# A change to a kernel

A Trainium2 kernel in raw Bass. Each change is traced through the code before it is run; then its result is given, and at the end why.

## The inputs

From the reference program:

~~~python
D_MODEL = 1024
BATCH = 1
SEQ = 256
DEPTH = 2
CHUNK = 64
N_MIXERS = 2
N_ATTN_LAYERS = (DEPTH + 1) // 2
N_REC_LAYERS = DEPTH // 2
N_HEADS = 16
HEAD_DIM = D_MODEL // N_HEADS
LEFT_CHUNKS = 8
BAND_CHUNKS = LEFT_CHUNKS + 1
BAND = BAND_CHUNKS * CHUNK
MAX_REL_DIST = 128
N_REL = 2 * MAX_REL_DIST + 1
NEG_INF = -1e30
D_RNN = D_MODEL
N_RG_BLOCKS = 8
RG_BLOCK = D_RNN // N_RG_BLOCKS
CONV_WIDTH = 4
RG_C = 8.0
D_FF = 4 * D_MODEL
RMS_EPS = 1e-6
N_A = DEPTH // 2
N_B = DEPTH - N_A
PLE_DIM = 256
RWKV_HEAD = 64
RWKV_HEADS = D_MODEL // RWKV_HEAD
DECAY_LORA = 64
ICLR_LORA = 64
GN_EPS = 64e-5
DIFF_HEAD = 64
DIFF_HEADS = D_MODEL // (2 * DIFF_HEAD)
ROPE_DIMS = DIFF_HEAD // 4
ROPE_THETA = 500000.0
Q_BLOCK = 128
NORM_EPS = 1e-6
SUBLN_EPS = 1e-5
_drawn_inputs = setup_inputs
def setup_inputs(seed=0):
    out = dict(first_inputs(seed))
    for name, value in second_inputs(seed + 1).items():
        if name != "x":
            out[name + "_2"] = value
    return out
def setup_inputs(seed=0):
    import zlib
    import numpy as np
    out = dict(_drawn_inputs(seed))
    spreads = {}
    factors = {'rec_b_ga': 8.0,
     'rec_b_gx': 8.0,
     'norm_post_2': 3.445,
     'a_lnx_g_2': 4.387,
     'a_lnx_b_2': 3.594,
     'kv_norm_2': 4.99,
     'b_subln_2': 6.981,
     'ple_norm_2': 3.707}
    for name, (base, spread) in spreads.items():
        noise = np.random.default_rng([zlib.crc32(name.encode()), seed]).standard_normal(out[name].shape)
        drawn = base * np.exp(spread * noise) if base else spread * noise
        out[name] = jnp.asarray(drawn.astype(out[name].dtype))
    for name, factor in factors.items():
        out[name] = (out[name] * factor).astype(out[name].dtype)
    return out
~~~

## The kernel

This version passes the check below. Parts that the changes do not touch are left out, as marked.

~~~python
from contextlib import ExitStack
import numpy as np
import concourse.bass as bass
from concourse import mybir
ALU = mybir.AluOpType
ACT = mybir.ActivationFunctionType
F32 = mybir.dt.float32
F32R = mybir.dt.float32r
AX = mybir.AxisListType
P = 128
SEQ, D = 256, 1024
NT, KT = SEQ // P, D // P
# ... lines 13 to 18 left out
W_RKVG, W_OUT_A, W_PLE0, W_KVQG, W_OUT_B, W_PLE1, W_TILES = 47, 55, 57, 60, 68, 70, 73
# ... lines 20 to 66 left out
def build(nc, x, xT, w, cols, rows, consts, relt, lora1, lora2, pT, lam, out):
    with ExitStack() as ctx:
# ... lines 69 to 84 left out
        psum = ctx.enter_context(nc.psum_tensor("psum", [P, 8, HALF], F32))
# ... lines 86 to 89 left out
        def c8(name):
            return col[:, COLS.index(name), :]
# ... lines 92 to 97 left out
        def view(off, *dims):
            n = int(np.prod(dims))
            assert off + n <= ARENA, (off, dims)
            return shaped(arena[:, off:off + n], dims)
# ... lines 102 to 112 left out
        def read(v):
            return v.bitcast(F32)
# ... lines 115 to 121 left out
        S = 2048
# ... lines 123 to 125 left out
        high_made, low_made, piece_used = sem("high_made"), sem("low_made"), sem("piece_used")
# ... lines 127 to 135 left out
        tp_filled = sem("tp_filled")
        tp_act, tp_dve = sem("tp_act"), sem("tp_dve")
# ... lines 138 to 144 left out
        BANK_OF, ACT_BANKS, DVE_BANKS, PREVIOUS, _last = [], [0], [0], [], {}
# ... lines 146 to 154 left out
        def bank_out(eng, g):
            if ACT_BANKS[g + 1]:
                eng.wait_ge(tp_act, ACT_BANKS[g + 1])
            if DVE_BANKS[g + 1]:
                eng.wait_ge(tp_dve, DVE_BANKS[g + 1])
        def hold_clock(bank, n, square=None):
            sq = ident if square is None else square
            for _ in range(n):
                nc.tensor.matmul(psum[:, bank, 0:P], sq, sq, start=True, stop=True)
        def pe_transposes(pe, inst, src, ready=None, blocks=range(4)):
            for b in blocks:
# ... lines 166 to 174 left out
                ins.then_inc(tp_filled, 1)
        def pe_transposes_of_tile(pe, inst, src, t, ready=None):
            for b in range(4):
                if ready is not None:
                    ready(b)
                g = 4 * inst + b
                if t == 0 and PREVIOUS[g] is not None:
                    bank_out(pe, PREVIOUS[g])
                for j in range(2):
                    ins = nc.tensor.transpose(psum[:, BANK_OF[g], (2 * j + t) * P:(2 * j + t + 1) * P],
                                              src[:, t, (2 * b + j) * P:(2 * b + j + 1) * P], ident)
                if t == 1:
                    ins.then_inc(tp_filled, 1)
        def pe_token_transposes(pe, inst, src, t, ready):
            for q in range(2):
                g = 4 * inst + 2 * t + q
                ready(2 * t + q)
                if PREVIOUS[g] is not None:
                    bank_out(pe, PREVIOUS[g])
                for j in range(4):
                    ins = nc.tensor.transpose(psum[:, BANK_OF[g], j * P:(j + 1) * P], src[:, t, (4 * q + j) * P:(4 * q + j + 1) * P],
                                              ident)
                ins.then_inc(tp_filled, 1)
# ... lines 198 to 200 left out
        def token_filling(g):
            return psum[:, BANK_OF[g], :].rearrange("p (j n) -> p j n", j=4)
        def token_high(act, inst, blocks):
            for b in blocks:
                g = 4 * inst + b
                act.wait_ge(tp_filled, g + 1)
                nc.scalar.copy(XH[token_block(g)], token_filling(g)).then_inc(tp_act, 1)
        def token_low(dve, inst, blocks):
            for b in blocks:
                g = 4 * inst + b
                dve.wait_ge(tp_act, ACT_BANKS[g + 1])
                nc.vector.tensor_tensor(XL[token_block(g)], token_filling(g), read(XH[token_block(g)]),
                                        ALU.subtract).then_inc(tp_dve, 1)
        def pe_transpose_pair(pe, inst, i, src, b):
            g = 4 * inst + i
            if PREVIOUS[g] is not None:
                bank_out(pe, PREVIOUS[g])
# ... lines 218 to 221 left out
            ins.then_inc(tp_filled, 1)
        def evacuate_pair(eng, inst, i, dst, b):
            g = 4 * inst + i
            eng.wait_ge(tp_filled, g + 1)
            dd = dst[:, 2 * b:2 * b + 2, :]
            if i % 2 == 0:
                nc.scalar.copy(dd, filling(g)).then_inc(tp_act, 1)
            else:
                nc.vector.tensor_copy(dd, filling(g)).then_inc(tp_dve, 1)
        def filling(g):
            return psum[:, BANK_OF[g], :].rearrange("p (j t) -> p j t", j=2)
        def evacuate(eng, inst, b, dst, gain=None):
            g = 4 * inst + b
            eng.wait_ge(tp_filled, g + 1)
            on_act = b % 2 == 0
            assert on_act == (eng is engines["act"])
            if gain is None:
                dd = dst[:, 2 * b:2 * b + 2, :]
                ins = nc.scalar.copy(dd, filling(g)) if on_act else nc.vector.tensor_copy(dd, filling(g))
            else:
                for j in range(2):
                    k = 2 * b + j
                    if on_act:
                        ins = nc.scalar.activation(dst[:, k, :], filling(g)[:, j, :], ACT.Copy, scale=gain[:, k:k + 1])
                    else:
                        ins = nc.vector.tensor_scalar(dst[:, k, :], filling(g)[:, j, :], gain[:, k:k + 1], None, ALU.mult)
            ins.then_inc(tp_act if on_act else tp_dve, 1)
        def evacuate_high(act, inst, *pairs, between=None, blocks=range(4)):
            for b in blocks:
                g = 4 * inst + b
                act.wait_ge(tp_filled, g + 1)
                for dst, gain in pairs:
                    if gain is None:
                        ins = nc.scalar.copy(dst[:, 2 * b:2 * b + 2, :], filling(g))
                    else:
                        for j in range(2):
                            k = 2 * b + j
                            ins = nc.scalar.activation(dst[:, k, :], filling(g)[:, j, :], ACT.Copy, scale=gain[:, k:k + 1])
                ins.then_inc(tp_act, 1)
                if between is not None:
                    between(b)
        def evacuate_low(dve, inst, *triples, blocks=range(4)):
            for b in blocks:
                g = 4 * inst + b
                dve.wait_ge(tp_act, ACT_BANKS[g + 1])
                for hi, dst, gain in triples:
                    if gain is None:
                        u = slice(2 * b, 2 * b + 2)
                        ins = nc.vector.tensor_tensor(dst[:, u, :], filling(g), read(hi[:, u, :]), ALU.subtract)
                    else:
                        for j in range(2):
                            k = 2 * b + j
                            ins = nc.vector.scalar_tensor_tensor(out=dst[:, k, :], in0=filling(g)[:, j, :],
                                                                 scalar=gain[:, k:k + 1], in1=read(hi[:, k, :]),
                                                                 op0=ALU.mult, op1=ALU.subtract)
                ins.then_inc(tp_dve, 1)
        def evacuated(eng, inst):
            bank_out(eng, 4 * inst + 3)
# ... lines 280 to 310 left out
        gate_act, ge_ready = sem("gate_act"), sem("ge_ready")
# ... lines 312 to 316 left out
        gate_pass, h_token, xb_high_made, xb_low_made = (sem(n) for n in ("gate_pass", "h_token", "xb_high_made", "xb_low_made"))
        out_pass, h_post = sem("out_pass"), sem("h_post")
        tail_sq, tail_var, tail_root = sem("tail_sq"), sem("tail_var"), sem("tail_root")
        qn, kn, vn = (view(i * S, NT, D) for i in (0, 1, 2))
        qT, kT = view(3 * S, KT, SEQ), view(4 * S, KT, SEQ)
        ones = view(0, P)
        on = view(5 * S, NT, D)
# ... lines 324 to 328 left out
        XH, XL, XBH, XBL = (shaped(place_r(name, at * S, S), (KT, SEQ)) for name, at in
                            (("x_high", 10), ("x_low", 11), ("xb_high", 6), ("xb_low", 7)))
        xT2, xTb2 = (XH, XL), (XBH, XBL)
        table_spot = little(1)
        def junk_at(i):
            return view((5 if i < 6 else 8) * S, NT, D)
# ... lines 335 to 346 left out
        def used_piece(eng, m):
            eng.wait_ge(piece_used, m + 1)
        def used(eng, n):
            used_piece(eng, 4 * n + 3)
        def piece_ready(pe, m):
            if m in PLAIN_PIECES:
                pe.wait_ge(piece_landed[m % RING], 16 * (m // RING + 1))
            else:
                pe.wait_ge(low_made, SPLITS[m] + 1)
                if m == 0:
                    pe.wait_ge(first_low, 1)
        def parts(lhs, rhs):
            return ((lhs[0], rhs[0]), (lhs[0], rhs[1]), (lhs[1], rhs[0]))
        def transposed(pe, inst):
            return lambda i: bank_out(pe, 4 * inst + i)
        def pe_piece(pe, n, i, bank, lhs):
            m = 4 * n + i
            for t in range(NT):
                tt = slice(t * P, (t + 1) * P)
                for j in range(2):
                    k = 2 * i + j
                    if n in PLAIN:
                        pairs = ((lhs[:, k, tt], raw(m, 2, HALF)[:, j, :]),)
                    else:
                        pairs = parts([x_[:, k, tt] for x_ in lhs], (high(m, 2, HALF)[:, j, :], low(m, 2, HALF)[:, j, :]))
# ... lines 372 to 374 left out
            ins.then_inc(piece_used, 1)
        def pe_piece_of_tile(pe, n, i, bank, lhs, t):
            m = 4 * n + i
            tt = slice(t * P, (t + 1) * P)
            for j in range(2):
                k = 2 * i + j
                pairs = parts([x_[:, k, tt] for x_ in lhs], (high(m, 2, HALF)[:, j, :], low(m, 2, HALF)[:, j, :]))
                for q, (a, b) in enumerate(pairs):
                    ins = nc.tensor.matmul(psum[:, bank + t, :], a, b, start=(k == 0 and q == 0), stop=(k == KT - 1 and q == 2))
            return ins
        def pe_chunk(pe, n, c, lhs, banks_free, ready=None):
            for i in range(4):
                piece_ready(pe, 4 * n + i)
                if ready is not None:
                    ready(i)
# ... lines 390 to 392 left out
        def pe_linear(pe, first, chunks, lhs, banks_free=None, ready=None):
            for c in range(chunks):
                pe_chunk(pe, first + c, c, lhs, banks_free, ready if c == 0 else None)
        def pe_feature_tile(pe, m, out, ready=None):
            piece_ready(pe, m)
            for k in range(KT):
                if ready is not None and k % 2 == 0:
                    ready(k // 2)
                for q, (a, b) in enumerate(parts((high(m, KT, P)[:, k, :], low(m, KT, P)[:, k, :]), [x_[:, k, :] for x_ in xT2])):
                    ins = nc.tensor.matmul(out, a, b, start=(k == 0 and q == 0), stop=(k == KT - 1 and q == 2))
            ins.then_inc(piece_used, 1)
        xn = view(0, NT, D)
# ... lines 405 to 410 left out
        vN, kap, bet, kN = (view(i * S, NT, D) for i in (0, 1, 2, 3))
        Pd, Pi, Pp, aN, rN = (view(i * S, NT, D) for i in (4, 5, 6, 7, 8))
        gN, tmp1, tmp2, sg = view(S, NT, D), view(0, NT, D), view(10 * S, NT, D), view(11 * S, NT, D)
# ... lines 414 to 421 left out
        xn5 = view(4 * S, NT, D)
        lora2_sb = view(8 * S, D)
# ... lines 424 to 432 left out
        XX = [view(WORK + 4096 * b + 3584, GR, HD) for b in range(2)]
        HF = KT // 2
        Sg = [[None] + [view(at + 256 * g, HF, 64) for g in range(3)] for at in (WORK + 8192, WORK)]
        stmp = [view(at + 768, HF, 64) for at in (WORK + 8192, WORK)]
        STATE_BANK, YS_BANKS = [3, 4], [(3, 7), (5, 6)]
        xg = view(9 * S, KT, SEQ)
        bonus_v = row[:, 0:2, :]
        bon = little(32).rearrange("p (t h) -> p t h", t=NT)
        pc = little(32).rearrange("p (f g) -> p f g", f=KT)
        nrm = [[little(16).rearrange("p (t h) -> p t h", t=NT) for _ in range(2)] for _ in range(2)]
# ... lines 443 to 449 stand in the diff
        mixture = {"k": xm[0], "w": view(4 * S, KT, SEQ), "a": view(5 * S, KT, SEQ), "v": xm[0], "r": xm[1], "g": xg}
        hg = view(7 * S, NT, D)
        tss = [little(4).rearrange("p (c t) -> p c t", c=2) for _ in range(3)]
        def of_tile(a, i, n, t):
            return a[:, 2 * i:2 * i + 2 * n].rearrange("p (i t) -> p i t", t=NT)[:, :, t]
        def part_added(m, t, c):
            return (h_ready, 2 * m + 2) if (t, c) == (1, 1) else (h_tile0, 3 * m + 2 * t + c + 1)
        DVE_AT = {s_: i for i, s_ in enumerate(["x0", "x1", 1, 2, 3, 4, 5, 6, 7, 8, 9, 10, 11])}
        ACT_AT = {s_: i for i, s_ in enumerate([2, 3, 4, 6, 8, 10, 11])}
        PE_AT = {s_: i for i, s_ in enumerate(["x0", "x1"] + list(range(1, 12)))}
# ... lines 460 to 470 left out
        kD, vD, qD, gD = (view(i * S, NT, D) for i in (0, 1, 2, 3))
        kDT, qDT, oD, oD2 = view(4 * S, KT, SEQ), view(5 * S, KT, SEQ), view(6 * S, NT, D), view(7 * S, NT, D)
# ... lines 473 to 479 left out
        KVQG_BANK = [0, 2, 0, 2, 0, 0, 0, 0]
        KVQG_X = [xTb2, xT2, xTb2, xTb2, xT2, xTb2, xT2, xT2]
# ... lines 482 to 498 left out
        def project_act(act, c):
            dst, half = QKV[c]
            used(act, W_QKV + c)
            nc.scalar.activation(dst[:, 0, half * HALF:(half + 1) * HALF], psum[:, QKV_BANK[c], :], ACT.Copy,
                                 scale=rstd[:, 0:1]).then_inc(qkv_act, 1)
# ... lines 504 to 551 left out
        def mlp_dve(dve, settle, m, i):
            for c in range(8):
                for b in range(2):
# ... lines 555 to 562 left out
                    nc.vector.tensor_tensor(zl[:, c % 2, u, :], zz[:, u, :], read(zh[:, c % 2, u, :]),
                                            ALU.subtract).then_inc(z_low, 1)
# ... lines 565 to 583 left out
        def mlp_pe(pe, m, inst):
            for kind, c in mlp_order():
                for f in range(4):
# ... lines 587 to 591 left out
                    elif c < 7:
                        piece_ready(pe, w2_piece(m, c, f))
# ... lines 594 to 597 left out
                        ins.then_inc(piece_used, 1)
            for t in range(NT):
                for half in range(2):
                    for f in range(4):
                        piece_ready(pe, w2_piece(m, 7, f))
                        pe.wait_ge(z_low, 16 * m + 14 + f // 2 + 1)
                        ins = w2_product(m, 7, f, t, half)
                        if (t, half) == (1, 1):
                            ins.then_inc(piece_used, 1)
# ... lines 607 to 618 left out
        def _(sp):
# ... lines 620 to 636 left out
            else:
                for t in range(NT):
                    sp.wait_ge(h_token, 4 + 2 * t + 2)
# ... lines 640 to 642 left out
        def _(pool):
            made = [0]
            def low_until(until):
                for m in range(made[0], until):
                    if m not in PLAIN_PIECES:
                        pool.wait_ge(high_made, SPLITS[m] + 1)
                        cuts = 1 if m // 4 in MLP_TILES else 2
                        if m == 0:
                            nc.gpsimd.tensor_tensor(low(0)[:, :HALF], raw(0)[:, :HALF], read(high(0))[:, :HALF],
                                                    ALU.subtract).then_inc(low_made, 1)
                            continue
                        for cut in range(cuts):
                            part = slice(cut * PIECE // cuts, (cut + 1) * PIECE // cuts)
                            ins = nc.gpsimd.tensor_tensor(low(m)[:, part], raw(m)[:, part], read(high(m))[:, part], ALU.subtract)
                        ins.then_inc(low_made, 1)
                made[0] = until
            def load_row(r):
                pool.dma_start(row[:, r % 5, :], bass.AP(rows.tensor, r * D, [[0, P], [1, D]])).then_inc(row_landed[r % 5], 16)
# ... lines 661 to 715 left out
            for i in range(4):
                u = slice(2 * i, 2 * i + 2)
                pool.wait_ge(xg_high, i + 1)
                nc.gpsimd.tensor_tensor(XBL[:, u, :], xg[:, u, :], read(XBH[:, u, :]), ALU.subtract).then_inc(xg_low, 1)
# ... lines 720 to 768 left out
        def _(act):
# ... lines 770 to 798 left out
            for b in range(4):
                act.wait_ge(xt_landed[min(b, 1)], 16)
                for k in (2 * b, 2 * b + 1):
                    ins = nc.scalar.activation(XH[:, k, :], x_cols[:, k, :], ACT.Copy, scale=c8("norm_mix0")[:, k:k + 1])
# ... lines 803 to 816 left out
            evacuate_high(act, T_O, (XH, None))
            split_for(W_O + 1)
            act.wait_ge(h_ready, 1)
            evacuate_high(act, T_H1, (XH, c8("norm_mlp0")))
            moments(1)
            act.wait_ge(decay_part, 1)
            nc.scalar.activation(spt[1], spt[0], ACT.Exp, scale=-1.0).then_inc(decay_part, 1)
# ... lines 824 to 826 left out
            def square_part(n, m, t, c, src, ready, junk):
                act.wait_ge(*ready)
                hl = slice(c * HALF, (c + 1) * HALF)
                nc.scalar.activation(view(junk * S, NT, D)[:, t, hl], src[:, t, hl], ACT.Square,
# ... lines 831 to 838 left out
            evacuate_high(act, T_N2, (XH, c8("norm_mix1")))
            act.wait_ge(cb_ready, 1)
            act.wait_ge(pad_zero, 1)
            def conv_start(i):
                used_piece(act, REC_AT[f"x{2 * i + 1}"])
                for j in range(2):
                    f = 2 * i + j
                    nc.scalar.activation(xb[:, f, 3:], psum[:, i, j * SEQ:(j + 1) * SEQ], ACT.Identity, bias=c8("b_in_x")[:, f:f + 1])
                    ins = nc.scalar.activation(xc[:, f, :], psum[:, i, j * SEQ:(j + 1) * SEQ], ACT.Identity, bias=cb[:, f:f + 1],
                                               scale=c8("conv_w3")[:, f:f + 1])
                ins.then_inc(x_read, 1)
                split_until(min(REC_AT[f"x{2 * i + 1}"] + 1 + RING, 4 * W_RO))
            def gates_out(i):
                used_piece(act, REC_AT[f"g{i}"])
                for j in range(2):
                    f = 2 * i + j
                    nc.scalar.activation(rg[:, f, :], psum[:, 4 + i % 2, j * SEQ:(j + 1) * SEQ], ACT.Tanh,
                                         bias=half_ga[:, f:f + 1], scale=0.5)
                    ins = nc.scalar.activation(ig[:, f, :], psum[:, 6 + i % 2, j * SEQ:(j + 1) * SEQ], ACT.Tanh,
                                               bias=half_gx[:, f:f + 1], scale=0.5)
# ... lines 859 to 868 left out
            def decays_of(q):
                for f in range(4 * q, 4 * q + 4):
                    ins = nc.scalar.activation(aa[:, f, :], rg[:, f, :], ACT.Exp, bias=nsp8[:, f:f + 1], scale=nsp8[:, f:f + 1])
                ins.then_inc(a_ready, 1)
                for f in range(4 * q, 4 * q + 4):
                    ins = nc.scalar.activation(th[:, f, :], rg[:, f, :], ACT.Tanh, bias=sp8[:, f:f + 1], scale=sp8[:, f:f + 1])
# ... lines 875 to 884 left out
            for q in range(2):
                act.wait_ge(m2_ready, q + 1)
                nc.scalar.activation(th[:, 4 * q:4 * q + 4, :], th[:, 4 * q:4 * q + 4, :], ACT.Sqrt,
                                     scale=0.25).then_inc(m_ready, 1)
            def branch(i):
                used_piece(act, REC_AT[f"y{2 * i + 1}"])
                for j in range(2):
                    f = 2 * i + j
                    ins = nc.scalar.activation(yg[:, f, :], psum[:, i, j * SEQ:(j + 1) * SEQ], ACT.Gelu_apprx_tanh,
                                               bias=c8("b_in_y")[:, f:f + 1])
                ins.then_inc(y_read, 1)
            def og_high_part(i):
                act.wait_ge(o_ready, 5 + i)
                u = slice(2 * i, 2 * i + 2)
                nc.scalar.copy(XBH[:, u, :], og[:, u, :]).then_inc(og_high, 1)
# ... lines 900 to 914 left out
            evacuate_high(act, T_H3, (XH, c8("norm_mlp1")))
# ... lines 916 to 922 left out
            for b in ODD_EVEN(T_N5)[0]:
                evacuate(act, T_N5, b, xTs[:, :, 1:SEQ + 1], c8("norm_pre0"))
# ... lines 925 to 957 left out
            nc.scalar.activation(Pd, cum, ACT.Exp, scale=-CD).then_inc(decays, 1)
            nc.scalar.activation(Pi, cum, ACT.Exp, scale=CD).then_inc(decays, 1)
            nc.scalar.activation(Pp, Pp, ACT.Exp, scale=-CD).then_inc(decays, 1)
# ... lines 961 to 979 left out
            for pp in range(GROUPS):
                for s_, b in ORDER:
# ... lines 982 to 1003 left out
                    elif s_ == 10:
                        ins = nc.scalar.activation(WU[b][:, 0:4, :], psum[:, B + 1, :].rearrange("p (q n) -> p q n", q=4),
                                                   ACT.Copy, scale=-1.0)
# ... lines 1007 to 1012 left out
                    if pp == 1 and b == 1 and s_ in (2, 4, 6, 8):
                        u = slice(2 * (s_ // 2 - 1), 2 * (s_ // 2))
                        nc.scalar.copy(XBH[:, u, :], xg[:, u, :]).then_inc(xg_high, 1)
# ... lines 1016 to 1024 left out
            for j in range(2):
# ... lines 1026 to 1028 left out
                evacuate_high(act, T_YA, (XH, None), blocks=(2 * j, 2 * j + 1))
            split_until(4 * W_OUT_A + 8)
            def square_half(src, c, t, e):
                nc.scalar.activation(view(8 * S, NT, D)[:, t, c * HALF:(c + 1) * HALF], src, ACT.Square,
                                     accum_out=pss[e][:, c, t:t + 1]).then_inc(part_sq, 1)
            def out_norm(i, first, e_n):
                used(act, first)
                square_half(pair_out(0)[:, 0], 0, 0, 2 * e_n)
                act.wait_ge(part_gain, 4 * e_n + 1)
                square_half(pair_out(0)[:, 1], 0, 1, 2 * e_n)
                for t in range(NT):
                    if t == 0:
                        act.wait_ge(out_pass, e_n + 1)
                    else:
                        used(act, first + 1)
                    square_half(pair_out(1)[:, t], 1, t, 2 * e_n)
                    tail_roots(i, 1, t, 2 * NT + 2 * NT * e_n + t + 1)
                    split_until(4 * first + 13 + t)
            def embed(i, tile, e_n, T):
# ... lines 1048 to 1050 left out
                e = 2 * e_n + 1
                split_until(4 * tile + 12)
                used(act, tile + 1)
                nc.scalar.activation(ge[:, :, 0:HALF], psum[:, 4:6, :], ACT.Sigmoid).then_inc(gate_act, 1)
                act.wait_ge(ge_ready, 3 * e_n + 1)
                for t in range(NT):
                    square_half(ge[:, t, 0:HALF], 0, t, e)
                split_until(4 * tile + 15)
                for t in range(NT):
                    if t == 0:
                        act.wait_ge(gate_pass, e_n + 1)
# ... lines 1062 to 1086 stand in the diff
            nc.scalar.activation(lame, lams, ACT.Exp).then_inc(lam_exp, 1)
            act.wait_ge(rstd_ready, STAT[8])
            def kvqg_act(c):
                dst, j = KVQG[c]
                used(act, W_KVQG + c)
                hl, bank = slice(j * HALF, (j + 1) * HALF), KVQG_BANK[c]
                if c < 6:
                    ins = nc.scalar.activation(dst[:, 0, hl], psum[:, bank, :], ACT.Copy, scale=rstd[:, 16:17])
                else:
                    for t in range(NT):
                        ins = nc.scalar.activation(dst[:, t, hl], psum[:, bank + t, :], ACT.Silu, scale=rstd[:, 16 + t:17 + t])
                ins.then_inc(kv_act, 1)
            for c in range(3):
                split_for(W_KVQG + c)
# ... lines 1101 to 1113 left out
            for hh in range(HEADS + 2):
                if hh < HEADS:
                    split_until(4 * W_KVQG + 12 + FILLED2[hh] + 7)
                if hh >= 2 and hh % 2 == 0:
# ... lines 1118 to 1122 left out
                    settle(nc.scalar.activation(r1, r1, ACT.Copy, scale=nlam))
                    for c in range(2):
                        buf = sd[:, (2 * g + c) % 4, :]
                        for t, cut in ((1, slice(0, 256)), (0, slice(256, 384))):
                            ins = nc.scalar.activation(buf[:, cut], buf[:, cut], ACT.Copy, scale=rd[g % 2][:, c, t:t + 1])
# ... lines 1128 to 1152 left out
            evacuate_high(act, T_OB, (XH, None), blocks=(0, 1))
            heads_square(1)
            heads_root(1)
            split_until(4 * W_KVQG + 40)
            evacuate_high(act, T_OB, (XH, None), blocks=(2, 3))
# ... lines 1158 to 1160 left out
        def _(dve):
# ... lines 1162 to 1167 left out
            def rms(i, n=D, eps=EPS):
# ... lines 1169 to 1183 left out
            for b in range(4):
                dve.wait_ge(xt_high, b + 1)
                for k in (2 * b, 2 * b + 1):
                    ins = nc.vector.scalar_tensor_tensor(out=XL[:, k, :], in0=x_cols[:, k, :], scalar=c8("norm_mix0")[:, k:k + 1],
                                                         in1=read(XH[:, k, :]), op0=ALU.mult, op1=ALU.subtract)
                ins.then_inc(xt_low, 1)
                if b == 0:
                    dve.wait_ge(high_made, 1)
                    nc.vector.tensor_tensor(low(0)[:, HALF:], raw(0)[:, HALF:], read(high(0))[:, HALF:],
                                            ALU.subtract).then_inc(first_low, 1)
# ... lines 1194 to 1219 left out
            evacuate_low(dve, T_O, (XH, XL, None))
            residual(W_O)
            evacuate_low(dve, T_H1, (XH, XL, c8("norm_mlp0")))
            rms(1)
            p_ = c8("a_param")
# ... lines 1225 to 1238 left out
            settle(nc.vector.tensor_tensor(cb, c8("b_in_x"), c8("conv_w3"), ALU.mult))
            nc.vector.tensor_tensor(cb, cb, c8("conv_b"), ALU.add).then_inc(cb_ready, 1)
            nc.vector.tensor_scalar(half_ga, c8("b_ga"), 0.5, None, ALU.mult)
            nc.vector.tensor_scalar(half_gx, c8("b_gx"), 0.5, None, ALU.mult)
# ... lines 1243 to 1252 left out
            for t in range(NT):
# ... lines 1254 to 1258 left out
                nc.vector.tensor_scalar(var[:, k], ss[:, k], 1.0 / D, EPS, ALU.mult, ALU.add).then_inc(tail_var, 1)
# ... lines 1260 to 1264 left out
            evacuate_low(dve, T_N2, (XH, XL, c8("norm_mix1")))
            for i in range(4):
                dve.wait_ge(x_read, i + 1)
                for tap in range(3):
                    wc = c8(f"conv_w{tap}")
# ... lines 1270 to 1277 left out
            def og_low_part(i):
                u = slice(2 * i, 2 * i + 2)
                dve.wait_ge(og_high, i + 1)
                nc.vector.tensor_tensor(XBL[:, u, :], og[:, u, :], read(XBH[:, u, :]), ALU.subtract).then_inc(og_low, 1)
# ... lines 1282 to 1325 left out
            evacuate_low(dve, T_H3, (XH, XL, c8("norm_mlp1")))
# ... lines 1327 to 1330 left out
            for t in range(NT):
# ... lines 1332 to 1340 left out
                nc.vector.tensor_scalar(var[:, k5], ss[:, k5], 1.0 / D, None, ALU.mult)
                settle(nc.vector.tensor_scalar(var[:, k4], ss[:, k4], 1.0 / D, EPS, ALU.mult, ALU.add))
# ... lines 1343 to 1349 left out
            def mix(i):
# ... lines 1351 to 1355 left out
                for k in range(KT):
                    if i == 0 and k % 2 == 0:
                        b = k // 2
                        if b in ODD_EVEN(T_N5)[1]:
                            evacuate(dve, T_N5, b, xTs[:, :, 1:SEQ + 1], c8("norm_pre0"))
                        bank_out(dve, 4 * T_N5 + b)
                        settle(nc.vector.tensor_tensor(dT[:, k:k + 2, :], xTs[:, k:k + 2, 0:SEQ], xTs[:, k:k + 2, 1:SEQ + 1],
                                                       ALU.subtract))
                    ins = nc.vector.scalar_tensor_tensor(out=mixture[name][:, k, :], in0=dT[:, k, :],
                                                         scalar=c8(f"mu{MU[name]}")[:, k:k + 1],
# ... lines 1366 to 1376 left out
            for i in range(4):
                u = slice(2 * i, 2 * i + 2)
                dve.wait_ge(r_high_made, i + 1)
                nc.vector.tensor_tensor(r_low[:, u, :], mixture["r"][:, u, :], read(r_high[:, u, :]), ALU.subtract).then_inc(r_low_made, 1)
            mix(5)
            four_banks = psum[:, 4:8, :].rearrange("p (t q) n -> p t (q n)", t=NT)
            for i, (dst, name) in enumerate(((sg, "w0"), (aN, "a0"))):
                r_ = row_of(name)
                dve.wait_ge(lora2_filled, i + 1)
                nc.vector.tensor_tensor(dst, four_banks, r_.unsqueeze(1).broadcast_to([P, NT, D]), ALU.add).then_inc(lora2_read, 1)
            def previous_sums():
                dve.wait_ge(cum_filled, 1)
                nc.vector.tensor_tensor(Pp, four_banks, sg, ALU.subtract).then_inc(cum_prev, 1)
            for j in range(2):
# ... lines 1391 to 1397 left out
                for t in range(NT):
                    ins = nc.vector.scalar_tensor_tensor(out=tmp2[:, t, hl], in0=aN[:, t, hl], scalar=1.0,
                                                         in1=row_of("k_a")[:, hl], op0=ALU.subtract, op1=ALU.mult)
# ... lines 1401 to 1450 left out
            def center(half):
# ... lines 1452 to 1455 left out
                nc.vector.tensor_tensor(yh[:, :, u], yh[:, :, u], ph(mu_y, half), ALU.subtract).then_inc(y_cent, 1)
# ... lines 1457 to 1472 left out
            for pp in range(GROUPS):
                for s_, b in ORDER:
# ... lines 1475 to 1510 left out
                    elif s_ in (7, 9):
                        ins = nc.vector.tensor_tensor(Z, Z, eight(0), ALU.subtract)
# ... lines 1513 to 1540 left out
            for j in range(2):
                if j == 1:
                    gated(1)
                evacuate_low(dve, T_YA, (XH, XL, None), blocks=(2 * j, 2 * j + 1))
            def out_gain(i, first, e_n, name, T):
                g_ = row_of(name)
                e = 2 * e_n
                used(dve, first)
                for t in (1, 0):
                    if t == 0:
                        dve.wait_ge(part_sq, 8 * e_n + 1)
                    nc.vector.tensor_tensor(posted[:, t, 0:HALF], psum[:, t, :], g_[:, 0:HALF], ALU.mult).then_inc(part_gain, 1)
                for t in range(NT):
                    k = slice(2 * i + t, 2 * i + t + 1)
                    dve.wait_ge(part_sq, 8 * e_n + 3 + t)
                    settle(nc.vector.tensor_tensor(ss[:, k], pss[e][:, 0, t:t + 1], pss[e][:, 1, t:t + 1], ALU.add))
                    nc.vector.tensor_scalar(var[:, k], ss[:, k], 1.0 / D, EPS, ALU.mult, ALU.add).then_inc(tail_var, 1)
                    nc.vector.tensor_tensor(posted[:, t, HALF:D], psum[:, 2 + t, :], g_[:, HALF:D], ALU.mult).then_inc(part_gain, 1)
                    dve.wait_ge(tail_root, 2 * NT + 2 * NT * e_n + t + 1)
                    settle(nc.vector.reciprocal(rstd[:, k], root[:, k]))
                    dve.wait_ge(part_gain, 4 * e_n + 3 + t)
                    for c in range(2):
                        hl = slice(c * HALF, (c + 1) * HALF)
                        nc.vector.scalar_tensor_tensor(out=h[:, t, hl], in0=posted[:, t, hl], scalar=rstd[:, k], in1=h[:, t, hl],
                                                       op0=ALU.mult, op1=ALU.add).then_inc(h_post, 1)
# ... lines 1566 to 1571 stand in the diff
                dve.wait_ge(gate_act, 3 * e_n + 1)
                nc.vector.tensor_tensor(ge[:, :, 0:HALF], psum[:, 0:2, :], ge[:, :, 0:HALF], ALU.mult).then_inc(ge_ready, 1)
                dve.wait_ge(ge_ready, 3 * e_n + 1)
                nc.vector.tensor_tensor(posted[:, :, 0:HALF], ge[:, :, 0:HALF],
                                        g_[:, 0:HALF].unsqueeze(1).broadcast_to([P, NT, HALF]), ALU.mult)
                for t in range(NT):
                    k = slice(2 * i + t, 2 * i + t + 1)
                    dve.wait_ge(gate_act, 3 * e_n + 2 + t)
# ... lines 1580 to 1585 stand in the diff
                    dve.wait_ge(tail_root, 3 * NT + 2 * NT * e_n + t + 1)
                    settle(nc.vector.reciprocal(rstd[:, k], root[:, k]))
                    for c in range(2):
                        hl = slice(c * HALF, (c + 1) * HALF)
                        nc.vector.scalar_tensor_tensor(out=h[:, t, hl], in0=posted[:, t, hl], scalar=rstd[:, k], in1=h[:, t, hl],
                                                       op0=ALU.mult, op1=ALU.add).then_inc(h_token, 1)
            out_gain(6, W_OUT_A, 0, "norm_post0", T_H6)
# ... lines 1593 to 1606 stand in the diff
            nc.vector.tensor_reduce(lams, lamp, AX.X, ALU.add).then_inc(lam_sum, 1)
            rms(8)
            dve.wait_ge(lam_exp, 1)
            settle(nc.vector.tensor_tensor(nlam, lame[:, 1:2], lame[:, 0:1], ALU.subtract))
            nc.vector.tensor_scalar(nlam, nlam, -LAM0, None, ALU.add).then_inc(lam_done, 1)
            def kvqg_dve(c):
                dst, j = KVQG[c]
                used(dve, W_KVQG + c)
                nc.vector.tensor_scalar(dst[:, 1, j * HALF:(j + 1) * HALF], psum[:, KVQG_BANK[c] + 1, :], rstd[:, 17:18], None,
                                        ALU.mult).then_inc(kv_dve, 1)
            for c in range(3):
# ... lines 1618 to 1668 left out
            evacuate_low(dve, T_OB, (XH, XL, None), blocks=(0, 1))
# ... lines 1670 to 1672 left out
            evacuate_low(dve, T_OB, (XH, XL, None), blocks=(2, 3))
# ... lines 1674 to 1677 left out
        def _(pe):
            pe.wait_ge(ones_set, 1)
            hold_clock(0, 18, ones)
# ... lines 1681 to 1689 left out
            def qkv_piece(c, i):
                piece_ready(pe, 4 * (W_QKV + c) + i)
# ... lines 1692 to 1709 left out
            bank_out(pe, 4 * T_Q + 3)
            for hh in range(HEADS + 3):
# ... lines 1712 to 1726 left out
                if hh == 7:
                    bank_out(pe, 4 * T_K + 3)
# ... lines 1729 to 1751 left out
            for t in range(NT):
                if t == 1:
                    hold_clock(0, 6)
                pe.wait_ge(xn_ready, t + 1)
                pe_transposes_of_tile(pe, T_N2, xn, t)
# ... lines 1757 to 1763 left out
            def rec_gates(i):
# ... lines 1765 to 1768 left out
                piece_ready(pe, m)
# ... lines 1770 to 1774 left out
                ins.then_inc(piece_used, 1)
# ... lines 1776 to 1790 left out
            for t in range(NT):
                if t == 1:
                    hold_clock(0, 16)
                pe.wait_ge(xn_ready, NT + t + 1)
                pe_transposes_of_tile(pe, T_N5, xn5, t)
# ... lines 1796 to 1800 left out
            def project_piece(name, c, i):
                piece_ready(pe, 4 * (W_RKVG + c) + i)
# ... lines 1803 to 2020 left out
            def gate_piece(j, i):
                if j == 0:
                    mixed("g")(i)
                piece_ready(pe, 4 * (W_RKVG + 6 + j) + i)
# ... lines 2025 to 2040 left out
            def out_by_token(first, e_n):
                for t in range(NT):
                    for i in range(4):
                        piece_ready(pe, 4 * (first + 1) + i)
                        ins = pe_piece_of_tile(pe, first + 1, i, 2, xT2, t)
                        if t == 1:
                            ins.then_inc(piece_used, 1)
                    if t == 0:
                        ins.then_inc(out_pass, 1)
            def embedding_half(tile, e_n, c):
                pe.wait_ge(part_sq, 8 * e_n + 2 * c + 2)
                pe.wait_ge(part_gain, 4 * e_n + 2 * c + 2)
# ... lines 2053 to 2057 left out
            def embed_pe(tile, e_n, T):
                pe.wait_ge(lor_landed, 48 + 16 * e_n)
                posted_rows = lambda b: pe.wait_ge(h_post, 4 * e_n + b + 1)
                for i in range(4):
                    piece_ready(pe, 4 * tile + i)
                embedding_half(tile, e_n, 0)
                pe_token_transposes(pe, T, h, 0, posted_rows)
                embedding_half(tile, e_n, 1).then_inc(piece_used, 4)
                for t in range(NT):
                    for i in range(4):
                        if t == 0 and i == 3:
                            pe_token_transposes(pe, T, h, 1, posted_rows)
                        piece_ready(pe, 4 * (tile + 1) + i)
                        bank_out(pe, 4 * T + 2 * t + i // 2)
                        ins = pe_piece_of_tile(pe, tile + 1, i, 4, xT2, t)
                        if t == 1:
                            ins.then_inc(piece_used, 1)
                for t in range(NT):
                    for i in range(4):
                        piece_ready(pe, 4 * (tile + 2) + i)
                        ins = pe_piece_of_tile(pe, tile + 2, i, 6, xT2, t)
                        if t == 1:
                            ins.then_inc(piece_used, 1)
                    if t == 0:
                        ins.then_inc(gate_pass, 1)
            def out_piece(first, T, i):
                piece_ready(pe, 4 * first + i)
                transposed(pe, T)(i)
                pe_piece(pe, first, i, 0, xT2)
            out_piece(W_OUT_A, T_YA, 0)
            pe.wait_ge(y_ready, 2)
            pe_transposes(pe, T_YA, yN, blocks=(2, 3))
            for i in (1, 2, 3):
# ... lines 2091 to 2120 stand in the diff
                if i == 1:
                    pe.wait_ge(roped, 1)
                    for b in range(2):
                        pe_transpose_pair(pe, T_KB, b, kD, b)
            kvqg_out(2)
            kvqg_piece(3, 0)
            pe.wait_ge(roped, 2)
            for b in range(2):
                pe_transpose_pair(pe, T_KB, 2 + b, qD, b)
            kvqg_piece(3, 1)
            bank_out(pe, 4 * T_KB + 3)
            for hh in range(HEADS + 5):
# ... lines 2133 to 2141 left out
                if hh < HEADS:
                    for n in range(FILLED2[hh], FILLED2[hh + 1]):
                        if n % 4 == 0:
                            kvqg_out((2, 3, 5, 6, 7)[n // 4])
                        kvqg_piece(3 + n // 4, n % 4)
                if hh == 5:
                    kvqg_out(4)
                if hh in (7, 9):
                    bank_out(pe, 4 * T_QB + (2 if hh == 7 else 3))
# ... lines 2151 to 2162 left out
                if 3 <= hh < HEADS + 3 and hh % 2 == 1:
# ... lines 2164 to 2170 left out
                    if hh == HEADS + 1:
                        hold_clock(7, 5)
# ... lines 2173 to 2186 left out
def layout(inp):
# ... lines 2188 to 2191 left out
    def rows_tile(wm, c):
        tiles.append(wm[c * HALF:(c + 1) * HALF].reshape(4, P, D).transpose(1, 0, 2).reshape(P, 4096))
# ... lines 2194 to 2202 left out
    def ple(i):
        half = f("ple_w_2")[i].reshape(2, P, D).transpose(1, 0, 2).reshape(P, 2048)
# ... lines 2205 to 2220 left out
    both = np.stack([gates, gates], 1).transpose(4, 0, 1, 2, 3, 5).reshape(P, 4096)
# ... lines 2222 to 2243 left out
    vals = {"norm_mix0": f("norm_mix")[0], "norm_mix1": f("norm_mix")[1], "norm_mlp0": f("norm_mlp")[0],
            "norm_mlp1": f("norm_mlp")[1], "b_in_x": b_in[:D], "b_in_y": b_in[D:], "conv_b": f("rec_conv_b")[0],
            "b_ga": f("rec_b_ga")[0].reshape(-1), "b_gx": f("rec_b_gx")[0].reshape(-1), "a_param": f("rec_a_param")[0],
            "norm_pre0": f("norm_pre_2")[0], "norm_pre1": f("norm_pre_2")[1], "kv_norm": f("kv_norm_2")}
# ... lines 2248 to 2266 left out
def kernel(**inputs):
# ... lines 2268 to 2272 left out
    out = nc.dram_tensor("out", (SEQ, D), F32, kind="ExternalOutput").ap()
    build(nc, **aps, out=out)
    r = run_bass_kernel_spmd(nc, [arrays], core_ids=[0])
    return r.results[0]["out"].reshape(1, SEQ, D)
~~~

## The check

Each version is built for the chip and then run in the instruction-level simulator with its race detector on. The run must end, and the outputs must be finite and agree with the reference within bounds. A version can fail by a data race, a semaphore race, a deadlock, NaN or inf, wrong values, a read of memory that it has not written, or a refusal by the build. The simulator fills memory that was never written with NaN and refuses most reads of bytes that still belong to an earlier tile.

## Change 1, to the kernel above

~~~diff
--- before.py
+++ after.py
@@ -443,7 +443,7 @@
         mu_y, vr_y, rt_y, rs_y = (little(32).rearrange("p (t h) -> p t h", t=NT) for _ in range(4))
         ge = view(5 * S, NT, D)
         pss = [little(4).rearrange("p (c t) -> p c t", c=2) for _ in range(4)]
-        posted = view(6 * S, NT, D)
+        posted = view(4 * S, NT, D)
         pT_sb = view(7 * S, 2, SEQ)
         MIXES = ["k", "w", "a", "r", "g", "v"]
         MU = {"r": 0, "k": 1, "v": 2, "g": 3, "w": 4, "a": 5}
@@ -1062,25 +1062,36 @@
                     else:
                         used(act, tile + 2)
                     nc.scalar.activation(ge[:, t, HALF:D], psum[:, 6 + t, :], ACT.Sigmoid).then_inc(gate_act, 1)
+                    if e_n == 0 and t == 1:
+                        kv_high(0)
                     act.wait_ge(ge_ready, 3 * e_n + 2 + t)
                     square_half(ge[:, t, HALF:D], 1, t, e)
                     tail_roots(i, 1, t, 3 * NT + 2 * NT * e_n + t + 1)
+            def kv_high(t):
+                tt = slice(t * P, (t + 1) * P)
+                for b in range(4):
+                    g = 4 * T_H7 + 2 * t + b // 2
+                    act.wait_ge(tp_filled, g + 1)
+                    for k in (2 * b, 2 * b + 1):
+                        ins = nc.scalar.activation(XBH[:, k, tt], token_filling(g)[:, k % 4, :], ACT.Copy,
+                                                   scale=c8("kv_norm")[:, k:k + 1])
+                    ins.then_inc(xb_high_made, 1)
+            def q_high(t):
+                tt = slice(t * P, (t + 1) * P)
+                for q in range(2):
+                    g = 4 * T_H7 + 2 * t + q
+                    act.wait_ge(xb_low_made, 4 * t + 2 * q + 2)
+                    for k in range(4 * q, 4 * q + 4):
+                        ins = nc.scalar.activation(XH[:, k, tt], token_filling(g)[:, k % 4, :], ACT.Copy,
+                                                   scale=c8("norm_pre1")[:, k:k + 1])
+                    ins.then_inc(tp_act, 1)
             out_norm(6, W_OUT_A, 0)
             embed(7, W_PLE0, 0, T_H6)
             split_until(4 * W_KVQG + 5)
-            for b in range(4):
-                act.wait_ge(tp_filled, 4 * T_H7 + b + 1)
-                for k in (2 * b, 2 * b + 1):
-                    ins = nc.scalar.activation(XBH[:, k, :], filling(4 * T_H7 + b)[:, k % 2, :], ACT.Copy,
-                                               scale=c8("kv_norm")[:, k:k + 1])
-                ins.then_inc(xb_high_made, 1)
+            q_high(0)
             split_until(4 * W_KVQG + 8)
-            for b in range(4):
-                act.wait_ge(xb_low_made, b + 1)
-                for k in (2 * b, 2 * b + 1):
-                    ins = nc.scalar.activation(XH[:, k, :], filling(4 * T_H7 + b)[:, k % 2, :], ACT.Copy,
-                                               scale=c8("norm_pre1")[:, k:k + 1])
-                ins.then_inc(tp_act, 1)
+            kv_high(1)
+            q_high(1)
             act.wait_ge(h_token, 4)
             moments(8)
             act.wait_ge(lam_sum, 1)
@@ -1566,6 +1577,25 @@
                         if t == 1:
                             token_low(dve, T, (c,))
                 token_low(dve, T, (2, 3))
+            def kv_low(t):
+                tt = slice(t * P, (t + 1) * P)
+                for b in range(4):
+                    dve.wait_ge(xb_high_made, 4 * t + b + 1)
+                    for k in (2 * b, 2 * b + 1):
+                        ins = nc.vector.scalar_tensor_tensor(out=XBL[:, k, tt], in0=token_filling(4 * T_H7 + 2 * t + b // 2)[:, k % 4, :],
+                                                             scalar=c8("kv_norm")[:, k:k + 1], in1=read(XBH[:, k, tt]),
+                                                             op0=ALU.mult, op1=ALU.subtract)
+                    ins.then_inc(xb_low_made, 1)
+            def q_low(t):
+                tt = slice(t * P, (t + 1) * P)
+                for q in range(2):
+                    g = 4 * T_H7 + 2 * t + q
+                    dve.wait_ge(tp_act, ACT_BANKS[g + 1])
+                    for k in range(4 * q, 4 * q + 4):
+                        ins = nc.vector.scalar_tensor_tensor(out=XL[:, k, tt], in0=token_filling(g)[:, k % 4, :],
+                                                             scalar=c8("norm_pre1")[:, k:k + 1], in1=read(XH[:, k, tt]),
+                                                             op0=ALU.mult, op1=ALU.subtract)
+                    ins.then_inc(tp_dve, 1)
             def embed_dve(i, e_n, name):
                 g_ = row_of(name)
                 e = 2 * e_n + 1
@@ -1580,6 +1610,8 @@
                     nc.vector.tensor_tensor(ge[:, t, HALF:D], psum[:, 2 + t, :], ge[:, t, HALF:D], ALU.mult).then_inc(ge_ready, 1)
                     dve.wait_ge(ge_ready, 3 * e_n + 2 + t)
                     settle(nc.vector.tensor_tensor(posted[:, t, HALF:D], ge[:, t, HALF:D], g_[:, HALF:D], ALU.mult))
+                    if e_n == 0 and t == 1:
+                        kv_low(0)
                     dve.wait_ge(part_sq, 4 * e + 3 + t)
                     settle(nc.vector.tensor_tensor(ss[:, k], pss[e][:, 0, t:t + 1], pss[e][:, 1, t:t + 1], ALU.add))
                     nc.vector.tensor_scalar(var[:, k], ss[:, k], 1.0 / D, EPS, ALU.mult, ALU.add).then_inc(tail_var, 1)
@@ -1593,14 +1625,9 @@
             dve.wait_ge(h_post, 4)
             embed_dve(7, 0, "ple_norm0")
             dve.wait_ge(h_token, 4)
-            for b in range(4):
-                dve.wait_ge(xb_high_made, b + 1)
-                for k in (2 * b, 2 * b + 1):
-                    ins = nc.vector.scalar_tensor_tensor(out=XBL[:, k, :], in0=filling(4 * T_H7 + b)[:, k % 2, :],
-                                                         scalar=c8("kv_norm")[:, k:k + 1], in1=read(XBH[:, k, :]),
-                                                         op0=ALU.mult, op1=ALU.subtract)
-                ins.then_inc(xb_low_made, 1)
-            evacuate_low(dve, T_H7, (XH, XL, c8("norm_pre1")))
+            q_low(0)
+            kv_low(1)
+            q_low(1)
             dve.wait_ge(lam_landed, 16)
             lv = lamb.rearrange("p (a b) d -> p a b d", b=2)
             settle(nc.vector.tensor_tensor(lamp, lv[:, :, 0, :], lv[:, :, 1, :], ALU.mult))
@@ -2091,30 +2118,34 @@
                 out_piece(W_OUT_A, T_YA, i)
             out_by_token(W_OUT_A, 0)
             embed_pe(W_PLE0, 0, T_H6)
-            def token_ready(t):
-                def ready(b):
-                    pe.wait_ge(h_token, 2 * t + b // 2 + 1)
-                    if t == 0:
-                        pe.wait_ge(gate_act, max(1, b))
-                return ready
+            embedded_rows = lambda b: pe.wait_ge(h_token, b + 1)
             pe.wait_ge(ge_ready, 1)
-            hold_clock(0, 8)
-            pe_transposes_of_tile(pe, T_H7, h, 0, token_ready(0))
-            hold_clock(0, 14)
-            pe_transposes_of_tile(pe, T_H7, h, 1, token_ready(1))
+            hold_clock(0, 22)
+            pe.wait_ge(gate_act, 1)
+            pe_token_transposes(pe, T_H7, h, 0, embedded_rows)
+            hold_clock(0, 12)
             def kvqg_out(n):
                 pe.wait_ge(kv_act, n)
                 pe.wait_ge(kv_dve, min(n, 6))
             def kvqg_piece(c, i):
                 piece_ready(pe, 4 * (W_KVQG + c) + i)
                 pe_piece(pe, W_KVQG + c, i, KVQG_BANK[c], KVQG_X[c])
-            for c in range(2):
-                for i in range(4):
-                    if c == 0:
-                        pe.wait_ge(xb_low_made, i + 1)
-                    else:
-                        transposed(pe, T_H7)(i)
-                    kvqg_piece(c, i)
+            for t in range(NT):
+                for c in range(2):
+                    for i in range(4):
+                        piece_ready(pe, 4 * (W_KVQG + c) + i)
+                        if c == 0:
+                            pe.wait_ge(xb_low_made, 4 * t + i + 1)
+                        else:
+                            bank_out(pe, 4 * T_H7 + 2 * t + i // 2)
+                            if i == 0 and t == 0:
+                                pe.wait_ge(ge_ready, 2)
+                        ins = pe_piece_of_tile(pe, W_KVQG + c, i, KVQG_BANK[c], KVQG_X[c], t)
+                        if t == 1:
+                            ins.then_inc(piece_used, 1)
+                    if (t, c) == (0, 0):
+                        pe.wait_ge(gate_act, 3)
+                        pe_token_transposes(pe, T_H7, h, 1, embedded_rows)
             kvqg_out(1)
             for i in range(4):
                 kvqg_piece(2, i)
~~~

### Trace

1. The hunks in order.
 - `posted` moves from `view(6 * S, ...)` to `view(4 * S, ...)`.
 - ACT: `embed` calls `kv_high(0)` after the third `gate_act`. `kv_high(t)` and `q_high(t)` write token halves of XBH and XH from T_H7 banks. The old block loops become `q_high(0)`, `kv_high(1)`, `q_high(1)`.
 - DVE: `kv_low(t)` and `q_low(t)` are defined. `kv_low(0)` runs inside `embed_dve` at t == 1; the tail runs `q_low(0)`, `kv_low(1)`, `q_low(1)`.
 - PE: T_H7 transposes become token-wise, and KVQG chunks 0 and 1 run by token tile in banks 0/1 and 2/3.
 - Semaphores touched: `tp_filled`, `tp_act`, `tp_dve`, `xb_high_made`, `xb_low_made`, `gate_act`, `ge_ready`, `h_token`, `piece_used`.

2. `posted`. XBH is placed at 6 * S, and `kv_high(0)` now writes it while `posted` is still live, so the move is needed. Is 4 * S free? `ge` starts at 5 * S, and `posted` fills exactly 4 * S to 5 * S. Of the printed views, `kT`, `Pd`, `xn5` and `mixture["w"]` are earlier. `kDT` comes later, evacuated from T_KB transposes that follow PE's `h_token` waits. For e_n = 1, DVE waits `used(dve, first)`, which follows PE's reads of `kDT`. No printed overlap is live.

3. XBL at 7 * S overlaps `pT_sb`. `kv_low(0)` waits `xb_high_made`, which follows `tp_filled` from T_H7. PE issues those transposes after `embedding_half(tile, e_n, 1)`, and matmuls finish in program order, so this closes.

4. Banks of T_H7. The old `pe.wait_ge(gate_act, max(1, b))` matches groups 0 to 3 sitting in banks 4, 5, 6, 7, since sigmoid 1 reads banks 4:6 and sigmoids 2 and 3 read 6 and 7. The new token-0 groups 0 and 1 (banks 4, 5) wait `gate_act` 1, and token 1 (banks 6, 7) waits `gate_act` 3. The allocation lines are left out, but these waits agree. `hold_clock(0, ...)` follows `ge_ready` 1, after DVE read banks 0:2. Chunk 1 token 0 writes bank 2 after `ge_ready` 2. Chunk 1 token 1 writes bank 3 after `h_token` 4, which follows `ge_ready` 3.

5. Does `kv_high(0)` inside `embed` deadlock? ACT waits `tp_filled` for groups 0 and 1. PE needs `h_token` 1 and 2. DVE's t = 0 trip needs tail root 3*2+0+1 = 7, which ACT's t = 0 trip produces earlier. DVE then waits `gate_act` 3, issued before `kv_high(0)`, and its `kv_low(0)` waits `xb_high_made` 1 to 4. ACT next waits `ge_ready` 3, which DVE posted before `kv_low(0)`. No cycle.

6. Piece residency. Chunks 0 and 1 are pieces 240 to 247, and `piece_used` now comes only on t = 1, so eight pieces must be resident. ACT runs `split_until(248)` before `kv_high(1)`, which PE's t = 1 needs. Would piece 247 need piece 240 used? RING is left out. In `embed`, `split_until(4 * tile + 12)` precedes `used(act, tile + 1)`, so piece 4*tile+11 is split when 4*tile+3 is the last piece known to be used, which fits a ring of eight. Then 247 needs 239, covered by `used(act, tile + 2)`. The Pool order of the low parts is left out. No cycle is shown.

7. Counts. `xb_high_made` and `xb_low_made` go 1 to 4 in token 0 and 5 to 8 in token 1. `q_high(0)` waits 2, 4 and `q_high(1)` waits 6, 8. PE waits 1 to 4, then 5 to 8. `tp_act` and `tp_dve` still rise once per group, in group order. XH token 0 is written after `used(act, tile + 2)`, so PE's reads of the old XH are complete. `scalar_tensor_tensor` takes one PSUM tensor and one SBUF tensor, which is legal.

8. Bank sharing between ACT and DVE. In the old loop, block b read `filling(4 * T_H7 + b)`, one bank per b, so DVE on block b and ACT on block b + 1 used different banks. Now `g = 4 * T_H7 + 2 * t + b // 2`. For t = 0, b = 0 and b = 1 are both group 0, bank 4; b = 2 and 3 are both bank 5. ACT increments `xb_high_made` after b = 0 and immediately starts b = 1 on bank 4, columns k = 2, 3. DVE's `dve.wait_ge(xb_high_made, 4 * t + b + 1)` passes at 1, and it reads `token_filling(...)[:, 0, :]` and `[:, 1, :]` of bank 4.

9. Does any wait separate them? `kv_high` waits only `tp_filled`, already met for the bank, and `kv_low` b = 0 waits only for count 1. Nothing orders ACT's b = 1 read against DVE's b = 0 read in bank 4. The same holds for bank 5 (b = 3 against b = 2), and in token 1 for banks 6 and 7. The Trainium skill's PSUM page says ScalarE and VectorE reading one bank and quadrant at once collide even at disjoint columns, read against read.

10. Can the two really overlap? DVE arrives after two half-row operations; ACT starts once the first token-0 transposes land, which follow `h_token` 1, before DVE's t = 1 work. Each ACT block is two activations. In `kv_low(1)`, DVE arrives after `q_low(0)` and can trail ACT by one block. Overlap is schedule-dependent, yet no edge forbids it.

11. Is such a conflict avoided elsewhere? In `out_gain`, DVE reads bank 1 first and waits `part_sq` before bank 0, while ACT waits `part_gain` before bank 1, though both only read. `q_high` waits `xb_low_made` for both blocks of its bank, with no data need. `token_low` waits for the whole group. The kernel orders same-bank reads by hand here; only the `kv_high`/`kv_low` pair lost its separation. Whether the detector counts read against read is not settled by any printed line.

12. Weighing: values, counts, placement and progress hold on the printed lines. The one fault is the unordered ACT and DVE access to T_H7 banks, first in bank 4 during `kv_high(0)`/`kv_low(0)`. The forecast is a PSUM bank conflict, with doubt over read-read detection.

Verdict before the run: it fails with a data race (chance of passing: 36 in 100).

### Result

The version failed with a data race.

~~~text
PsumBankConflict: PSUM bank conflict (core 0): DVE READ(psum) and the earlier Activation READ(psum) both use PSUM bank 4, partitions 0-31, and nothing orders them: the earlier instruction is Activation instruction #571 and engine DVE is only synchronized with Activation instructions through #569.
Prior Instruction I-2766 : ACT Activation out=[dt.float32r@xb_high_54_set+768:[[2048, 128], [1, 128]]] in=[dt.float32@psum_set+2432:[[4096, 128], [1, 128]], 0, dt.float32@col_set+131:[[184, 128], [1, 1]], 0] func=ActivationFunctionType.Copy  update:S[xb_high_made]++1
Current Instruction I-4219 : DVE TensorScalarPtr wait:S[xb_high_made]>=1 out=[dt.float32r@xb_low_55_set:[[2048, 128], [1, 128]]] in=[dt.float32@psum_set+2048:[[4096, 128], [1, 128]], dt.float32@col_set+128:[[184, 128], [1, 1]], dt.float32@xb_high_54_set:[[2048, 128], [1, 128]]] op0=AluOpType.mult reverse0=False op1=AluOpType.subtract reverse1=False apply_transpose=False is_tensor_scalar_addr=False is_scalar_tensor_tensor=True is_tensor_tensor_scan=False negate_second_output=False 
~~~

## Trying a fix

Steps 8 and 9 found it: Activation #571 is the b = 1 read of bank 4 (offset 2432), DVE the b = 0 read (offset 2048), and `xb_high_made` >= 1 covers only #569. `kv_low` has to wait for both blocks of each bank.

~~~diff
--- before.py
+++ after.py
@@ -1581,5 +1581,5 @@
                 tt = slice(t * P, (t + 1) * P)
                 for b in range(4):
-                    dve.wait_ge(xb_high_made, 4 * t + b + 1)
+                    dve.wait_ge(xb_high_made, 4 * t + 2 * (b // 2) + 2)
                     for k in (2 * b, 2 * b + 1):
                         ins = nc.vector.scalar_tensor_tensor(out=XBL[:, k, tt], in0=token_filling(4 * T_H7 + 2 * t + b // 2)[:, k % 4, :],
~~~

The waits become 2, 2, 4, 4 for token 0 and 6, 6, 8, 8 for token 1, so ACT has left a bank before DVE enters it; `q_high` already waits for DVE in return. `kv_high` never waits for `kv_low` of its own token, so no cycle arises there. The total of eight is unchanged. What remains is a later fault hidden by this one, likely in piece residency, whose lines are left out. Chance of passing: 83 in 100.

The patched version passed the check.

The run confirms that the wait for both blocks of a bank removes the reported conflict and that no second fault shows; the patched version was not run on a chip. It cures the fault and keeps the whole token-wise change. It gives up only DVE's start on a bank's first block before ACT has finished the second, while ACT's reads of the next bank may still overlap DVE's.

## Why change 1 failed

The rule that decides it is in the message and in the Trainium skill's PSUM page: ScalarE and VectorE reads of one bank and quadrant conflict when nothing orders them, even at disjoint columns.

Before the change, `filling(4 * T_H7 + b)` gave each block its own bank, and ACT's second pass waited `xb_low_made` for that block.

If the two reads overlapped on a chip (not run), the page says an error is raised and colliding reads mostly return wrong data.

The trace in hindsight. The forecast of the failure was right, and steps 8 and 9 decided it.

Recounted: tail root 7, pieces 240 to 247, `split_until` at 248, and `xb_high_made` 1 to 4 then 5 to 8 all agree with the code.

Step 6 assumed a ring of eight and which pieces were already known to be used; both rest on left-out lines. Step 4 inferred the banks from the old waits; the message confirms bank 4 for group 0. Step 11's doubt is settled: the detector counts a read against a read. The patched version carries the changes weighed in steps 2 to 7, and its run named no second fault.

To carry over. When a re-tiling puts two blocks of a handoff between two engines into one PSUM bank, check that the waits still order each access of one engine against each access of the other to the same bank and quadrant, in whichever direction, reads included.
